# A change to a kernel

A Trainium2 kernel in raw Bass. Each change is traced through the code before it is run; then its result is given, and at the end why.

## The inputs

From the reference program:

~~~python
D_MODEL = 1024
BATCH = 1
SEQ = 512
DEPTH = 1
SB_HEADS = 8
SB_HEAD_DIM = 64
SB_WIDTH = SB_HEADS * SB_HEAD_DIM
SB_BLOCK = 128
GLA_HEADS = 4
GLA_DK = 64
GLA_DV = 128
GLA_KW = GLA_HEADS * GLA_DK
GLA_VW = GLA_HEADS * GLA_DV
GLA_RANK = 16
GLA_TAU = 16.0
GLA_CHUNK = 64
D_FF = 2816
CONV_WIDTH = 3
EPS = 1e-6
IN_SIZES = (SB_WIDTH, SB_WIDTH, SB_WIDTH,
            GLA_KW, GLA_KW, GLA_VW, GLA_VW,
            GLA_RANK,
            D_MODEL, D_MODEL)
IN_TOTAL = sum(IN_SIZES)
DEPTH_2 = 2
GRID_W = 64
POOL_WINDOWS = (2, 4, 8, 16)
N_POOL_GROUPS = 4
POOL_GROUP_DIM = D_MODEL // 8
POOL_DIM = N_POOL_GROUPS * POOL_GROUP_DIM
ATT_HEADS = 8
ATT_KV_HEADS = 2
ATT_HEAD_DIM = D_MODEL // 16
ATT_Q_DIM = ATT_HEADS * ATT_HEAD_DIM
ATT_KV_DIM = ATT_KV_HEADS * ATT_HEAD_DIM
Q_BLOCK = 128
ROPE_THETA = 10000.0
EVEN_IN_DIM = POOL_DIM + ATT_Q_DIM + 2 * ATT_KV_DIM
EVEN_MIX_DIM = POOL_DIM + ATT_Q_DIM
MLSTM_HEADS = 8
MLSTM_QK_DIM = D_MODEL // 16
N_GATES = 4 * MLSTM_HEADS
def setup_inputs(seed=0):
    out = dict(first_inputs(seed))
    for name, value in second_inputs(seed + 1).items():
        if name != "x":
            out[name + "_2"] = value
    return out
def setup_inputs(seed=0):
    import zlib
    import numpy as np
    out = dict(_drawn_inputs(seed))
    spreads = {}
    factors = {'norm_mix_g': 2.862,
     'b_gate': 8.0,
     'b_alpha': 3.321,
     'gla_norm_g': 7.572,
     'norm_ffn_g': 3.556,
     'conv_b': 8.0,
     'ev_b_pool_2': 5.955,
     'ev_q_gain_2': 8.0,
     'ev_k_gain_2': 8.0,
     'od_conv_b_2': 24.249}
    for name, (base, spread) in spreads.items():
        noise = np.random.default_rng([zlib.crc32(name.encode()), seed]).standard_normal(out[name].shape)
        drawn = base * np.exp(spread * noise) if base else spread * noise
        out[name] = __import__('jax').numpy.asarray(drawn.astype(out[name].dtype))
    for name, factor in factors.items():
        out[name] = (out[name] * factor).astype(out[name].dtype)
    return out
~~~

## The kernel

This version passes the check below. Parts that the changes do not touch are left out, as marked.

~~~python
from contextlib import ExitStack
import math
import numpy as np
import concourse.bass as bass
from concourse import mybir
F = mybir.dt.float32
R = mybir.dt.float32r
ALU = mybir.AluOpType
ACT = mybir.ActivationFunctionType
AX_X = mybir.AxisListType.X
P = 128
T = 512
# ... lines 13 to 21 left out
GLA_H, GLA_DV, GLA_C = 4, 128, 64
# ... lines 23 to 32 left out
PAR_W = _n
CST_COLS = {}
_n = 0
for _name, _w in (("ident", P), ("ntri", P), ("ones", P), ("nones", P), ("neg_strict", P), ("keep_strict", P),
                  ("gla_mask", P), ("bd64", P), ("rot", P), ("neg_fwd", P), ("neg_bwd", P)):
    CST_COLS[_name] = (_n, _w)
    _n += _w
CST_W = _n
GLA_W = T + 256
ROPE_W = 2 * T
POOL_W = 5 * T
PAD = 8
WIDTH = {"F": 2048, "T": 2048, "KV": 2048, "S": 1024, "B": 1024, "D": HALF * P}
STAGES = [("sb_q", "F", 2), ("sb_k", "F", 2), ("sb_v", "T", 2),
          ("g_q", "F", 1), ("g_k", "F", 1),
          ("g_v", "T", 2), ("g_r", "F", 2), ("g_a", "S", 1), ("gates", "F", 8), ("branch", "B", 8),
          ("out", "F", 4), ("up0", "F", HALF), ("down0", "D", KT), ("up1", "F", HALF), ("down1", "D", KT),
          ("pool_u", "F", 2), ("att_q", "F", 2), ("att_kv", "KV", 1), ("att_out", "F", 4),
          ("e_up0", "F", HALF), ("e_down0", "D", KT), ("e_up1", "F", HALF), ("e_down1", "D", KT),
          ("ml_qk", "F", 4), ("ml_v", "T", 4), ("ml_g", "S", 1), ("ml_o", "F", 4), ("ml_out", "F", 4),
          ("o_up0", "F", HALF), ("o_down0", "D", KT), ("o_up1", "F", HALF), ("o_down1", "D", KT)]
C0, KIND, COUNT = {}, {}, {}
_c = 0
for _name, _k, _cnt in STAGES:
    C0[_name], KIND[_name], COUNT[_name] = _c, _k, _cnt
    _c += _cnt
N_CHUNKS = _c
ROW0, ROWS = {}, {}
for _name, _k, _cnt in STAGES:
    ROW0[_name] = ROWS.get(WIDTH[_k], 0)
    ROWS[WIDTH[_k]] = ROW0[_name] + _cnt
ADA_N = 24
def end_of(stage):
    return C0[stage] + COUNT[stage]
def build(nc, xT, w2048, w1024, w1408, ada, par_d, cst_d, gla_d, rope_d, pool_d, outT):
    with ExitStack() as ctx:
        def sb(name, shape, dt=F):
            return ctx.enter_context(nc.sbuf_tensor(name, shape, dt))
        def sem(name):
            return ctx.enter_context(nc.semaphore(name))
        h = sb("h", [P, KT, T])
        xh, xl = sb("xh", [P, KT, T], R), sb("xl", [P, KT, T], R)
        raw = sb("raw", [P, 2, 2048])
        wh, wl = sb("wh", [P, 2, 2048], R), sb("wl", [P, 2, 2048], R)
        zh, zl = sb("zh", [P, HALF, T], R), sb("zl", [P, HALF, T], R)
        par, cst = sb("par", [P, PAR_W]), sb("cst", [P, CST_W])
        mod = sb("mod", [P, 2, 48])
        cond = sb("cond", [P, KT])
        small = sb("small", [P, 256])
        arena = sb("arena", [P, 28, T])
        pairs = ctx.enter_context(nc.psum_tensor("pairs", [P, 4, T], F))
        aux = ctx.enter_context(nc.psum_tensor("aux", [P, 4, T], F))
        def pc(name, i=0, n=1):
            return par[:, PAR_COLS[name][0] + i:PAR_COLS[name][0] + i + n]
        def pc_at(name, i):
            return par[:, bass.ds(i + PAR_COLS[name][0], 1)]
        def cm(name):
            return cst[:, CST_COLS[name][0]:CST_COLS[name][0] + CST_COLS[name][1]]
        raw_full = [sem("raw_full0"), sem("raw_full1")]
        hi_done, lo_done = sem("hi_done"), sem("lo_done")
        mm_done = sem("mm_done")
        drained = sem("drained")
        consts = sem("consts")
        x_in = [sem(f"x_in{i}") for i in range(4)]
# ... lines 97 to 103 stand in the diff
            pairs_n = (end - c) // 2
            if pairs_n > 1:
                with eng.Fori(0, pairs_n) as i:
                    body(i * 2 + c, c % 2, i * 2 + (c - c0))
                    body(i * 2 + (c + 1), (c + 1) % 2, i * 2 + (c + 1 - c0))
            elif pairs_n == 1:
                body(c, c % 2, c - c0)
                body(c + 1, (c + 1) % 2, c + 1 - c0)
            c += 2 * pairs_n
            if c < end:
                body(c, c % 2, c - c0)
        def is_static(c):
            return isinstance(c, int)
        S = {}
        def s(name):
            if name not in S:
                S[name] = sem(name)
            return S[name]
        NORM_OF = {"n_mix": 0, "n_ffn": 1, "n_final": 2, "n_e1": 3, "n_e2": 4, "n_o1": 5, "n_o2": 6}
        NORM_AFTER = {"n_mix": None, "n_ffn": "out", "n_final": "down1", "n_e1": None, "n_e2": "att_out",
                      "n_o1": "e_down1", "n_o2": "ml_out"}
        SQ_GROUPS = {"n_mix": (4, 2), "n_ffn": (4, 2), "n_final": (8, 1), "n_e1": (8, 1), "n_e2": (4, 2),
                     "n_o1": (8, 1), "n_o2": (4, 2)}
        SQ_BASE, base = {}, 0
        for name, (count, _) in SQ_GROUPS.items():
            SQ_BASE[name] = base
            base += count
        NORM_OF_STAGE = {stage: name for name, stage in NORM_AFTER.items() if stage}
        sq_zero = s("sq_zero")
        sq_done, sq_acc = s("sq_done"), s("sq_acc")
        sq_sum = s("sq_sum")
        rstd_done = s("rstd_done")
        xn_done, xh_done, x_ready = s("xn_done"), s("xh_done"), s("x_ready")
        h_final = s("h_final")
        SQ = [arena[:, 22:24, :], arena[:, 24:26, :]]
        SQ_ACC = arena[:, 26:28, :]
        RSTD = arena[:, 2, :]
        LNV = arena[:, 3, :]
        XN = arena[:, 4:6, :]
        def norm_cols(name):
            if name in ("n_mix", "n_ffn", "n_final"):
                key = {"n_mix": "norm_mix", "n_ffn": "norm_ffn", "n_final": "norm_final"}[name]
                return (lambda k: pc(key, k)), None
            layer, second = (0, 1) if name[2] == "e" else (1, 1)
            base = 0 if name[3] == "1" else 24
            return ((lambda k: mod[:, layer, base + 8 + k:base + 9 + k]),
                    (lambda k: mod[:, layer, base + k:base + k + 1]))
        def square(a, name, g, tiles, slot):
            if not (is_static(g) and g < 2):
                a.wait_ge(sq_acc, g - 1)
            a.wait_ge(consts, 32)
            a.activation(SQ[slot][:, 0:SQ_GROUPS[name][1], :], tiles, ACT.Square).then_inc(sq_done, 1)
        def square_zero(v, name):
            if NORM_OF[name]:
                v.wait_ge(sq_sum, NORM_OF[name])
            v.memset(SQ_ACC, 0.0).then_inc(sq_zero, 1)
            v.wait_ge(sq_zero, NORM_OF[name] + 1)
        def square_add(v, name, g, slot):
            w = SQ_GROUPS[name][1]
            v.wait_ge(sq_done, g + 1)
            if not (is_static(g) and g < 1):
                v.wait_ge(sq_acc, g)
            v.tensor_tensor(SQ_ACC[:, 0:w, :], SQ_ACC[:, 0:w, :], SQ[slot][:, 0:w, :], ALU.add).then_inc(sq_acc, 1)
        def norm_act(a, name):
            n = NORM_OF[name]
            if name == "n_mix":
                a.wait_ge(consts, 32)
# ... lines 171 to 176 stand in the diff
                    square(a, name, SQ_BASE[name] + k, h[:, k:k + 1, :], k % 2)
            a.preload_act_table_set("natural_log_exp_and_others")
            a.wait_ge(sq_sum, n + 1)
            a.activation(LNV, aux[:, 0, :], ACT.Ln, scale=1.0 / D, bias=pc("eps")).then_inc(s("norm_ln"), 1)
            a.wait_ge(s("norm_ln"), n + 1)
            a.activation(RSTD, LNV, ACT.Exp, scale=-0.5).then_inc(rstd_done, 1)
            if name == "n_final":
                return
            _, shift = norm_cols(name)
            m = n if n < 2 else n - 1
            for k in range(KT):
                a.wait_ge(xn_done, KT * m + k + 1)
                if shift is None:
                    a.activation(xh[:, k, :], XN[:, k % 2, :], ACT.Copy).then_inc(xh_done, 1)
                else:
                    a.activation(xh[:, k, :], XN[:, k % 2, :], ACT.Identity, bias=shift(k)).then_inc(xh_done, 1)
        def norm_pe(p, name):
            n = NORM_OF[name]
            groups, w = SQ_GROUPS[name]
            if n:
                p.wait_ge(rstd_done, n)
            p.wait_ge(consts, 32)
            p.wait_ge(sq_acc, SQ_BASE[name] + groups)
            for i in range(w):
                mm = p.matmul(aux[:, 0, :], cm("ones"), SQ_ACC[:, i, :], start=(i == 0), stop=(i == w - 1))
            mm.then_inc(sq_sum, 1)
        def norm_dve(v, name):
            n = NORM_OF[name]
            scale, shift = norm_cols(name)
            if name == "n_mix":
                square_zero(v, name)
                for i in range(4):
                    square_add(v, name, i, i % 2)
            v.wait_ge(rstd_done, n + 1)
            if name == "n_final":
                square_zero(v, "n_e1")
                for k in range(KT + 1):
                    if k < KT:
                        v.scalar_tensor_tensor(h[:, k, :], h[:, k, :], scale(k), RSTD, ALU.mult, ALU.mult
                                               ).then_inc(h_final, 1)
                    if k:
                        square_add(v, "n_e1", SQ_BASE["n_e1"] + k - 1, (k - 1) % 2)
                return
            m = n if n < 2 else n - 1
            for k in range(KT + 1):
                if k < KT:
                    if k >= 2:
                        v.wait_ge(x_ready, KT * m + k - 1)
                    v.scalar_tensor_tensor(XN[:, k % 2, :], h[:, k, :], scale(k), RSTD, ALU.mult, ALU.mult
                                           ).then_inc(xn_done, 1)
                if k:
                    v.wait_ge(xh_done, KT * m + k)
                    src, dst = XN[:, (k - 1) % 2, :], xl[:, k - 1, :]
                    hi = xh[:, k - 1, :].bitcast(F)
                    if shift is None:
                        v.tensor_tensor(dst, src, hi, ALU.subtract).then_inc(x_ready, 1)
                    else:
                        v.scalar_tensor_tensor(dst, src, shift(k - 1), hi, ALU.add, ALU.subtract
                                               ).then_inc(x_ready, 1)
        def hi_part(a, c, slot):
            a.wait_ge(raw_full[slot], c * 8 + (16 if slot == 0 else 8))
            if not (is_static(c) and c < 2):
                a.wait_ge(mm_done, c - 1)
            a.activation(wh[:, slot, :], raw[:, slot, :], ACT.Copy).then_inc(hi_done, 1)
        def linear_pe(p, stage, ready=None, norm=None):
# ... lines 242 to 245 left out
            def first(c, slot, l):
                p.wait_ge(lo_done, c + 1)
                if not (is_static(c) and c < 2):
                    p.wait_ge(drained, c - 1)
                for k in range(KT):
                    p.wait_ge(x_ready, KT * norm + k + 1)
                    for m in range(2):
                        for w, part in passes:
                            at = k * 256 + m * P
                            mm = p.matmul(pairs[:, 2 * slot + m, :], w[:, slot, at:at + P], (xh, xl)[part][:, k, :],
                                          start=(k == 0 and w is wh and part == 0), stop=(k == KT - 1 and part == 1))
                mm.then_inc(mm_done, 1)
                ada_step_pe(c, slot, l)
            def ada_step_pe(c, slot, l):
                if stage in ADA_OF:
                    ada_pe(p, l + (ADA_OF[stage] - 1), 1 - ada_slot(stage, slot), 0 if ADA_OF[stage] < ADA_N else 1)
            def body(c, slot, l):
                p.wait_ge(lo_done, c + 1)
                if not (is_static(c) and c < 2):
                    p.wait_ge(drained, c - 1)
                src = (zh, zl) if stage in ("att_out", "ml_out") else (xh, xl)
                if kind in ("F", "KV"):
                    for m in range(2 if kind == "F" else 1):
                        for k in range(KT):
                            for w, part in passes:
                                at = k * 256 + m * P
                                mm = p.matmul(pairs[:, 2 * slot + m, :], w[:, slot, at:at + P], src[part][:, k, :],
                                              start=(k == 0 and w is wh and part == 0),
                                              stop=(k == KT - 1 and part == 1))
                if kind in ("T", "KV"):
                    n = 256 if kind == "T" else P
                    for tb in range(TB):
# ... lines 278 to 281 left out
                        for k in range(KT):
                            for w, part in passes:
                                at = k * 256 + (0 if kind == "T" else P)
                                mm = p.matmul(dst, src[part][:, k, tb * P:(tb + 1) * P], w[:, slot, at:at + n],
                                              start=(k == 0 and w is wh and part == 0),
                                              stop=(k == KT - 1 and part == 1))
                if kind in ("S", "B", "D"):
                    src = (xh, xl) if kind == "S" else (zh, zl)
                    tiles = {"S": [range(KT)], "B": [range(4), range(4, 8)], "D": [range(HALF)]}[kind]
                    for m, ks in enumerate(tiles):
                        for k in ks:
                            for w, part in passes:
                                mm = p.matmul(pairs[:, 2 * slot + m, :], w[:, slot, k * P:(k + 1) * P],
                                              src[part][:, k, :],
                                              start=(k == ks[0] and w is wh and part == 0),
# ... lines 297 to 299 left out
            if norm is None:
                chunk_loop(p, stage, body)
            else:
                chunk_loop(p, stage, first, hi=1)
                chunk_loop(p, stage, body, lo=1)
        def hi_only(a, stage):
            last = 1 if end_of(stage) == N_CHUNKS else 0
            norm = NORM_OF_STAGE.get(stage)
            def body(c, slot, l):
                hi_part(a, c + 1, 1 - slot)
                if norm:
                    w = SQ_GROUPS[norm][1]
                    a.wait_ge(drained, c + 1)
                    square(a, norm, l + SQ_BASE[norm], h[:, bass.ds(l * w, w), :], slot)
            chunk_loop(a, stage, body, hi=COUNT[stage] - last)
        def drain_copy(v, stage, dst, scale=1.0):
            def body(c, slot, l):
# ... lines 317 to 320 left out
                v.tensor_scalar(dst(l), src, scale, None, ALU.mult).then_inc(drained, 1)
            chunk_loop(v, stage, body)
        def drain_residual(v, stage, gate=None):
            def body(c, slot, l):
                v.wait_ge(mm_done, c + 1)
                if KIND[stage] == "D":
                    tile = h[:, bass.ds(l, 1), :]
                    if gate is None:
                        v.tensor_tensor(tile, pairs[:, 2 * slot:2 * slot + 1, :], tile, ALU.add).then_inc(drained, 1)
                    else:
                        v.scalar_tensor_tensor(tile, pairs[:, 2 * slot:2 * slot + 1, :], gate(l), tile,
                                               ALU.mult, ALU.add).then_inc(drained, 1)
                elif gate is None:
                    tile = h[:, bass.ds(l * 2, 2), :]
                    v.tensor_tensor(tile, pairs[:, 2 * slot:2 * slot + 2, :], tile, ALU.add).then_inc(drained, 1)
                else:
# ... lines 337 to 340 left out
                    ins.then_inc(drained, 1)
# ... lines 342 to 345 left out
            if norm:
                square_zero(v, norm)
                chunk_loop(v, stage, body, hi=1)
                chunk_loop(v, stage, body_add, lo=1)
                last = COUNT[stage] - 1
                square_add(v, norm, SQ_BASE[norm] + last, (C0[stage] + last) % 2)
            else:
                chunk_loop(v, stage, body)
        UP_N = {"up0": 0, "up1": 1, "e_up0": 2, "e_up1": 3, "o_up0": 4, "o_up1": 5}
# ... lines 355 to 361 left out
        def up_act(a, stage):
            first = stage in ("up0", "up1")
            n0 = UP_N[stage] * HALF
            def body(c, slot, l):
                hi_part(a, c + 1, 1 - slot)
# ... lines 367 to 375 left out
                a.wait_ge(consts, 32)
                a.activation(zh[:, bass.ds(l, 1), :], HID[:, slot:slot + 1, :], ACT.Copy).then_inc(hid_hi, 1)
            chunk_loop(a, stage, body)
        def up_dve(v, stage):
            first = stage in ("up0", "up1")
            n0 = UP_N[stage] * HALF
            half = HALF if stage in ("up1",) else 0
            def body(c, slot, l):
                f = l + n0
                if stage in ADA_OF:
                    ada_dve(v, l + ADA_OF[stage], ada_slot(stage, slot))
# ... lines 387 to 401 left out
                v.tensor_tensor(zl[:, bass.ds(l, 1), :], HID[:, slot:slot + 1, :],
                                zh[:, bass.ds(l, 1), :].bitcast(F), ALU.subtract).then_inc(drained, 1)
            chunk_loop(v, stage, body)
# ... lines 405 to 408 left out
        ADA_OF = {"up0": 2, "up1": 2 + HALF, "e_up0": ADA_N + 2, "e_up1": ADA_N + 2 + HALF}
        def ada_load(sp, A, slot):
            if not (is_static(A) and A < 2):
                sp.wait_ge(ada_acc_done, A - 1)
            sp.dma_start(ada_raw[:, slot, :], ada[bass.ds(A, 1), :, :].rearrange("a p n -> p (a n)")
                         ).then_inc(ada_full[slot], 16)
        def ada_dve(v, A, slot):
            v.wait_ge(ada_full[slot], A * 8 + (16 if slot == 0 else 8))
            if not (is_static(A) and A < 2):
                v.wait_ge(ada_sum, A - 1)
            acc = ada_acc[:, slot, :]
            v.tensor_scalar(acc, ada_raw[:, slot, 0:256], cond[:, 0:1], None, ALU.mult).then_inc(ada_step, 1)
            for k in range(1, KT):
                v.wait_ge(ada_step, A * (KT - 1) + k)
                v.scalar_tensor_tensor(acc, ada_raw[:, slot, k * 256:(k + 1) * 256], cond[:, k:k + 1], acc,
                                       ALU.mult, ALU.add).then_inc(ada_step if k < KT - 1 else ada_acc_done, 1)
        def ada_pe(p, A, slot, layer):
            p.wait_ge(ada_acc_done, A + 1)
            for m in range(2):
                mm = p.matmul(aux[:, 1, bass.ds((A - layer * ADA_N) * 2 + m, 1)], ada_acc[:, slot, m * P:(m + 1) * P],
                              cm("ones")[:, 0:1], start=True, stop=True)
            mm.then_inc(ada_sum, 1)
# ... lines 431 to 433 left out
        def mod_dve(v, layer):
            v.wait_ge(ada_sum, ADA_N * (layer + 1))
            v.tensor_tensor(mod[:, layer, :], aux[:, 1, 0:48], pc("ada_b", 48 * layer, 48), ALU.add
                            ).then_inc(mod_done, 1)
            v.wait_ge(mod_done, 2 * layer + 1)
            two = mod[:, layer, :].rearrange("p (a b) -> p a b", a=2)[:, :, 8:16]
# ... lines 440 to 449 left out
        z_hi, z_lo = sem("z_hi"), sem("z_lo")
        SB_N = SB_H * TB
        def sb_pe(p):
            p.wait_ge(drained, end_of("sb_v"))
# ... lines 454 to 471 left out
            def pv(n):
# ... lines 473 to 475 left out
                if n % (2 * TB) == 0 and n:
                    p.wait_ge(z_lo, n // (2 * TB))
# ... lines 478 to 512 left out
        def sb_dve(v):
            def out_lo(pr):
                v.wait_ge(z_hi, pr + 1)
                v.tensor_tensor(zl[:, pr, :], aux[:, 3, :], zh[:, pr, :].bitcast(F), ALU.subtract).then_inc(z_lo, 1)
# ... lines 517 to 556 left out
        def gla_pe(p):
            p.wait_ge(drained, end_of("g_a"))
# ... lines 559 to 608 left out
        def gla_act(a):
            a.wait_ge(drained, end_of("g_r"))
# ... lines 611 to 638 left out
        def gla_dve(v):
# ... lines 640 to 672 left out
            for n, (j, c) in enumerate(STEPS):
# ... lines 674 to 676 left out
                for r in (0, 64):
# ... lines 678 to 681 left out
                    else:
                        end = c * GLA_C + GLA_C - 1
                        ins = v.scalar_tensor_tensor(new, G_S[r:r + 64, j, c, :], G_EQ[r:r + 64, j, end:end + 1],
# ... lines 685 to 687 left out
            for hd in range(GLA_H):
                v.wait_ge(g_rs, hd + 1)
                if hd >= 2:
                    v.wait_ge(z_lo, 4 + hd - 1)
# ... lines 692 to 697 left out
                v.tensor_tensor(zl[:, 4 + hd, :], t, zh[:, 4 + hd, :].bitcast(F), ALU.subtract).then_inc(z_lo, 1)
# ... lines 699 to 703 left out
        def gates_dve(v):
            def body(c, slot, l):
# ... lines 706 to 709 left out
                ins.then_inc(drained, 1)
            chunk_loop(v, "gates", body)
        def gates_act(a):
            def body(c, slot, l):
                hi_part(a, c + 1, 1 - slot)
                a.wait_ge(drained, c + 1)
                a.wait_ge(consts, 32)
                tile = GATE[:, bass.ds(l * 2, 2), :]
                a.activation(tile, tile, ACT.Sigmoid).then_inc(gate_done, 1)
            chunk_loop(a, "gates", body)
        def branch_dve(v):
            v.wait_ge(gate_done, COUNT["gates"])
            def body(c, slot, l):
# ... lines 723 to 729 left out
                v.tensor_tensor(xl[:, bass.ds(l, 1), :], BY[:, slot:slot + 1, :], xh[:, bass.ds(l, 1), :].bitcast(F),
                                ALU.subtract).then_inc(drained, 1)
            chunk_loop(v, "branch", body)
        def branch_act(a):
            def body(c, slot, l):
                hi_part(a, c + 1, 1 - slot)
                a.wait_ge(br_y, l + 1)
                a.wait_ge(consts, 32)
                a.activation(xh[:, bass.ds(l, 1), :], BY[:, slot:slot + 1, :], ACT.Copy).then_inc(br_hi, 1)
            chunk_loop(a, "branch", body)
# ... lines 740 to 788 left out
        def pool_out_dve(v):
            for g in range(5):
# ... lines 791 to 794 left out
                if g:
                    v.wait_ge(z_hi, 8 + g)
                    v.tensor_tensor(zl[:, g - 1, :], UP[:, g - 1, PAD:PAD + T], zh[:, g - 1, :].bitcast(F),
                                    ALU.subtract).then_inc(z_lo, 1)
# ... lines 799 to 810 left out
        def att_pe(p):
# ... lines 812 to 837 left out
            def values(hd):
                r = (hd % 2) * 64
                p.wait_ge(e_tc, TB * (hd + 1))
                if hd % 2 == 0 and hd:
                    p.wait_ge(z_lo, 12 + hd // 2)
# ... lines 843 to 854 left out
        def att_act(a):
            for x in range(5):
                if x == 0:
                    a.wait_ge(drained, end_of("att_kv"))
# ... lines 859 to 889 left out
        def att_dve(v):
# ... lines 891 to 914 left out
            def out_lo(pr):
                v.wait_ge(z_hi, 12 + pr + 1)
                v.tensor_tensor(zl[:, 4 + pr, :], aux[:, 3, :], zh[:, 4 + pr, :].bitcast(F), ALU.subtract
                                ).then_inc(z_lo, 1)
# ... lines 919 to 937 left out
        def conv5_dve(v):
# ... lines 939 to 943 left out
            def body(c, slot, l):
# ... lines 945 to 947 left out
                v.tensor_scalar(pads[:, :, 2:T + 2], pairs[:, 2 * slot:2 * slot + 2, :], 1.0, None, ALU.mult
                                ).then_inc(drained, 1)
                v.wait_ge(drained, c + 1)
# ... lines 951 to 965 left out
            chunk_loop(v, "ml_qk", body)
# ... lines 967 to 972 left out
        def gate_rows_dve(v):
            def body(c, slot, l):
# ... lines 975 to 978 left out
                v.tensor_scalar(rows["gf"][0:GROW, :], b[64:64 + GROW, :], pc("gate_b", 1)[64:64 + GROW], -1.0,
                                ALU.add, ALU.mult).then_inc(drained, 1)
            chunk_loop(v, "ml_g", body)
        def scans_dve(v):
            v.wait_ge(drained, end_of("ml_g"))
# ... lines 984 to 1040 left out
        def ml_pe(p):
            p.wait_ge(drained, end_of("ml_g"))
# ... lines 1043 to 1045 left out
            for hd in range(ML_H):
# ... lines 1047 to 1059 left out
                for i in range(TB):
                    for d in range(2):
                        (lo, hi), _, _ = span(d, i)
                        p.wait_ge(k_s, 8 * hd + 2 * i + d + 1)
                        e = ME[:, 2 * d + i % 2, lo:hi]
                        p.matmul(pairs[:, d, lo:hi], MV[:, i, hd * P:(hd + 1) * P], e, start=(i == 0),
                                 stop=(i == TB - 1), skip_group_check=True)
                        p.matmul(pairs[:, 2 + d, lo:hi], cm("ones"), e, start=(i == 0), stop=(i == TB - 1),
# ... lines 1068 to 1076 left out
        def ml_act(a):
            for hd in range(ML_H):
# ... lines 1079 to 1083 left out
                for i in range(TB):
                    for d in range(2):
                        _, (dlo, dhi), (lo, hi) = span(d, i)
# ... lines 1087 to 1092 left out
                        if hi > lo:
                            a.activation(e[:, lo:hi], M_EM[:, d, lo:hi], ACT.Exp,
# ... lines 1095 to 1112 left out
        def ml_dve(v):
            for hd in range(ML_H):
                def diag(i, d):
                    _, (lo, hi), _ = span(d, i)
# ... lines 1117 to 1119 left out
                        v.wait_ge(k_e, step - 3)
                    v.scalar_tensor_tensor(M_DG[:, (step % 4) * P:(step % 4 + 1) * P], M_EM[:, d, lo:hi],
                                           M_UT[:, i, hd + 32 * d:hd + 32 * d + 1], cm("neg_fwd" if d == 0 else
                                                                                      "neg_bwd"),
                                           ALU.add, ALU.add).then_inc(k_dg, 1)
                for i in range(TB):
                    for d in range(2):
                        (lo, hi), _, _ = span(d, i)
                        step = 8 * hd + 2 * i + d
                        diag(i, d)
                        v.wait_ge(k_e, step + 1)
                        v.wait_ge(k_z, 4 * hd + i + 1)
                        e = ME[:, 2 * d + i % 2, lo:hi]
                        v.scalar_tensor_tensor(e, aux[:, i % 2, lo:hi], SB_D ** -0.5, e, ALU.mult, ALU.mult
                                               ).then_inc(k_s, 1)
                for d in range(2):
                    v.wait_ge(k_emx, 2 * hd + d + 1)
                    v.wait_ge(k_pv, 8 * hd + 7 + d)
                    den = pairs[:, 2 + d, :]
                    em = M_EM[:, d, :]
                    v.tensor_tensor(em, den, em, ALU.max).then_inc(k_dm, 1)
                    v.wait_ge(k_dm, 4 * hd + 2 * d + 1)
                    v.scalar_tensor_tensor(em, den, -1.0, em, ALU.mult, ALU.max).then_inc(k_dm, 1)
                for d in range(2):
                    v.wait_ge(k_r, 2 * hd + d + 1)
                    v.tensor_tensor(M_H[:, d, :], pairs[:, d, :], M_EM[:, d, :], ALU.mult).then_inc(k_h, 1)
                v.wait_ge(k_h, 2 * hd + 2)
                v.tensor_tensor(M_H[:, 0, :], M_H[:, 0, :], M_H[:, 1, :], ALU.add).then_inc(k_hs, 1)
                v.wait_ge(k_mr, hd + 1)
                if hd % 2 == 0 and hd:
                    v.wait_ge(k_keep, hd // 2)
                dst = MQK[:, 4 + hd // 2, :] if hd % 2 else M_HOLD
                v.scalar_tensor_tensor(dst, M_H[:, 0, :], pc("head_gain", hd), M_HS, ALU.mult, ALU.mult
                                       ).then_inc(k_hn, 1)
                if hd % 2:
                    v.tensor_copy(MQK[:, hd // 2, :], M_HOLD).then_inc(k_keep, 1)
        OSIG = arena[:, 16:20, :]
        OV = arena[:, 20:24, :]
        o_sig, o_val = sem("o_sig"), sem("o_val")
        def ml_o_act(a):
            def body(c, slot, l):
                hi_part(a, c + 1, 1 - slot)
                a.wait_ge(mm_done, c + 1)
                a.activation(OSIG[:, 2 * slot:2 * slot + 2, :], pairs[:, 2 * slot:2 * slot + 2, :], ACT.Sigmoid
                             ).then_inc(o_sig, 1)
                a.wait_ge(o_val, l + 1)
                a.wait_ge(consts, 32)
                a.activation(zh[:, bass.ds(l * 2, 2), :], OV[:, 2 * slot:2 * slot + 2, :], ACT.Copy).then_inc(z_hi, 1)
            chunk_loop(a, "ml_o", body)
        def ml_o_dve(v):
            v.wait_ge(k_keep, ML_H // 2)
            def body(c, slot, l):
                v.wait_ge(o_sig, l + 1)
                for m in range(2):
                    ins = v.tensor_tensor(OV[:, 2 * slot + m:2 * slot + m + 1, :], MQK[:, bass.ds(l + 4 * m, 1), :],
                                          OSIG[:, 2 * slot + m:2 * slot + m + 1, :], ALU.mult)
                ins.then_inc(o_val, 1)
                v.wait_ge(z_hi, l + (16 + 1))
                v.tensor_tensor(zl[:, bass.ds(l * 2, 2), :], OV[:, 2 * slot:2 * slot + 2, :],
                                zh[:, bass.ds(l * 2, 2), :].bitcast(F), ALU.subtract).then_inc(drained, 1)
            chunk_loop(v, "ml_o", body)
        block = ctx.enter_context(nc.Block())
        streams = {2048: w2048, 1024: w1024, HALF * P: w1408}
        def gate_col(layer, base):
# ... lines 1184 to 1207 stand in the diff
                    sp.dma_start(raw[:, slot, 0:w], streams[w][bass.ds(l + ROW0[stage], 1), :, :]
# ... lines 1209 to 1215 stand in the diff
            sp.wait_ge(stored, 16 * KT)
        @block.gpsimd
        def _(g):
            for stage, kind, _ in STAGES:
                w = WIDTH[kind]
                def body(c, slot, l):
                    g.wait_ge(hi_done, c + 1)
                    g.tensor_tensor(wl[:, slot, 0:w], raw[:, slot, 0:w], wh[:, slot, 0:w].bitcast(F), ALU.subtract
                                    ).then_inc(lo_done, 1)
# ... lines 1225 to 1231 stand in the diff
            for stage in ("sb_q", "sb_k", "sb_v"):
                hi_only(a, stage)
            sb_act(a)
            for stage in ("g_q", "g_k", "g_v", "g_r", "g_a"):
                hi_only(a, stage)
            gla_act(a)
            gates_act(a)
            branch_act(a)
            hi_only(a, "out")
            norm_act(a, "n_ffn")
            for i in range(2):
                up_act(a, f"up{i}")
                hi_only(a, f"down{i}")
            a.wait_ge(drained, end_of("up1"))
            a.dma_start(ROPE[:, :, :], rope_d.rearrange("p (a t) -> p a t", t=T)).then_inc(rope_in, 16)
            a.dma_start(POOLC[:, :, :], pool_d.rearrange("p (a t) -> p a t", t=T)).then_inc(pool_in, 16)
            norm_act(a, "n_final")
            norm_act(a, "n_e1")
            for stage in ("pool_u", "att_q", "att_kv"):
                hi_only(a, stage)
            pool_out_act(a)
            att_act(a)
            hi_only(a, "att_out")
            norm_act(a, "n_e2")
            for i in range(2):
                up_act(a, f"e_up{i}")
                hi_only(a, f"e_down{i}")
            norm_act(a, "n_o1")
            hi_only(a, "ml_qk")
            a.wait_ge(m_conv, 40)
            a.activation(MQK, MQK, ACT.Silu).then_inc(m_silu, 1)
            for stage in ("ml_v", "ml_g"):
                hi_only(a, stage)
            a.preload_act_table_set("natural_log_exp_and_others")
            scans_act(a)
            ml_act(a)
            ml_o_act(a)
            hi_only(a, "ml_out")
            norm_act(a, "n_o2")
            for i in range(2):
                up_act(a, f"o_up{i}")
                hi_only(a, f"o_down{i}")
        @block.vector
        def _(v):
            norm_dve(v, "n_mix")
            drain_copy(v, "sb_q", lambda l: SBQ[:, bass.ds(l * 2, 2), :], SB_D ** -0.5)
            drain_copy(v, "sb_k", lambda l: SBK[:, bass.ds(l * 2, 2), :])
            drain_copy(v, "sb_v", lambda l: SBV[:, :, bass.ds(l * 256, 256)])
            sb_dve(v)
            drain_copy(v, "g_q", lambda l: GQ, SB_D ** -0.5)
            drain_copy(v, "g_k", lambda l: GK)
            drain_copy(v, "g_v", lambda l: GV[:, :, bass.ds(l * 256, 256)])
            drain_copy(v, "g_r", lambda l: GR[:, bass.ds(l * 2, 2), :])
            def low_rank(c, slot, l):
                v.wait_ge(mm_done, c + 1)
                v.tensor_copy(G_A[0:16, :], pairs[0:16, 2 * slot, :]).then_inc(drained, 1)
            chunk_loop(v, "g_a", low_rank)
# ... lines 1289 to 1303 stand in the diff
                    mod_dve(v, 0)
                drain_residual(v, f"down{i}")
            norm_dve(v, "n_final")
            v.wait_ge(mod_done, 2)
            norm_dve(v, "n_e1")
            v.wait_ge(x_ready, KT * 3)
            v.memset(UP[:, :, 0:PAD], 0.0)
            v.memset(UP[:, :, PAD + T:UW], 0.0).then_inc(u_zero, 1)
            v.wait_ge(u_zero, 1)
            drain_copy(v, "pool_u", lambda l: UP[:, bass.ds(l * 2, 2), PAD:PAD + T])
            v.wait_ge(drained, end_of("pool_u"))
            pool_dve(v)
            drain_copy(v, "att_q", lambda l: AQ[:, bass.ds(l * 2, 2), :])
            def kv(c, slot, l):
                v.wait_ge(mm_done, c + 1)
                v.tensor_copy(AK, pairs[:, 2 * slot, :])
                v.tensor_copy(AV, pairs[:, 2 * slot + 1, :].rearrange("p (b n) -> p b n", n=P)).then_inc(drained, 1)
# ... lines 1321 to 1330 stand in the diff
                    mod_dve(v, 1)
                drain_residual(v, f"e_down{i}", gate_col(0, 40))
            v.wait_ge(mod_done, 4)
            norm_dve(v, "n_o1")
            conv5_dve(v)
            drain_copy(v, "ml_v", lambda l: MV[:, :, bass.ds(l * 256, 256)])
            gate_rows_dve(v)
            scans_dve(v)
            ml_dve(v)
            ml_o_dve(v)
            drain_residual(v, "ml_out", gate_col(1, 16))
            norm_dve(v, "n_o2")
            for i in range(2):
                up_dve(v, f"o_up{i}")
                drain_residual(v, f"o_down{i}", gate_col(1, 40))
        @block.tensor
        def _(p):
            norm_pe(p, "n_mix")
            linear_pe(p, "sb_q", norm=0)
            linear_pe(p, "sb_k")
            linear_pe(p, "sb_v")
            sb_pe(p)
            for stage in ("g_q", "g_k", "g_v", "g_r", "g_a"):
                linear_pe(p, stage)
            gla_pe(p)
# ... lines 1356 to 1363 stand in the diff
                    ada_pe(p, ADA_N - 1, (ADA_N - 1) % 2, 0)
                linear_pe(p, f"down{i}", (drained, end_of(f"up{i}")))
            norm_pe(p, "n_final")
            norm_pe(p, "n_e1")
            linear_pe(p, "pool_u", norm=2)
            linear_pe(p, "att_q")
            linear_pe(p, "att_kv")
# ... lines 1371 to 1378 stand in the diff
                    ada_pe(p, 2 * ADA_N - 1, 1, 1)
                linear_pe(p, f"e_down{i}", (drained, end_of(f"e_up{i}")))
            norm_pe(p, "n_o1")
            linear_pe(p, "ml_qk", norm=4)
            linear_pe(p, "ml_v")
            linear_pe(p, "ml_g")
            scans_pe(p)
            ml_pe(p)
            p.wait_ge(k_hn, ML_H)
            linear_pe(p, "ml_o")
            linear_pe(p, "ml_out", (drained, end_of("ml_o")))
            norm_pe(p, "n_o2")
            for i in range(2):
                linear_pe(p, f"o_up{i}", norm=5 if i == 0 else None)
                linear_pe(p, f"o_down{i}", (drained, end_of(f"o_up{i}")))
def chunks_of(w, cols):
    k, n = w.shape
    return np.ascontiguousarray(w.reshape(k // P, P, n // cols, cols).transpose(2, 1, 0, 3)).reshape(
        n // cols, P, k // P * cols)
def constant_matrices():
    r = np.arange(P)
    s_, t_ = r[:, None], r[None, :]
    rot = np.zeros((P, P), np.float32)
    rot[r[1::2], r[0::2]] = -1.0
    rot[r[0::2], r[1::2]] = 1.0
    mats = {
        "ident": s_ == t_, "ntri": -1.0 * (s_ >= t_), "ones": np.ones((P, P)), "nones": -np.ones((P, P)),
        "neg_strict": NEG * (s_ >= t_), "keep_strict": s_ < t_,
        "gla_mask": (s_ <= t_) & (s_ // GLA_C == t_ // GLA_C), "bd64": s_ // 64 == t_ // 64, "rot": rot,
        "neg_fwd": NEG * (s_ > t_), "neg_bwd": NEG * (s_ < t_),
    }
    return np.concatenate([np.asarray(mats[n], np.float32) for n in CST_COLS], axis=1)
def rope_tables():
    t = np.arange(T)
    inv = np.float32(10000.0) ** (-np.arange(16, dtype=np.float32) / np.float32(16))
    ang = np.concatenate([(t // 64).astype(np.float32)[:, None] * inv, (t % 64).astype(np.float32)[:, None] * inv],
                         axis=1)
    rows = [np.tile(np.repeat(f(ang).T, 2, axis=0), (2, 1)) for f in (np.cos, np.sin)]
    return np.concatenate(rows, axis=1).astype(np.float32)
def pool_reciprocals():
    t = np.arange(T)
    rows = []
    for w in (2, 4, 8, 16):
        lo, hi = np.clip(t - w // 2, 0, T), np.clip(t + w - w // 2, 0, T)
        rows.append(np.float32(1.0) / (hi - lo).astype(np.float32))
    return np.broadcast_to(np.concatenate(rows)[None], (P, 4 * T)).astype(np.float32)
def lay_out(i):
    f32 = np.float32
    w_in = i["w_in"][0]
    at = np.cumsum([0, 512, 512, 512, 256, 256, 512, 512, 16, 1024, 1024])
    cut = lambda n: w_in[:, at[n]:at[n + 1]]
    def pad_cols(w, places):
        out = np.zeros((w.shape[0], P), f32)
        for (a, b), place in places:
            out[:, place:place + b - a] = w[:, a:b]
        return out
    def paired(a, g):
        k = a.shape[0]
        return np.concatenate([a.reshape(k, -1, 1, P), g.reshape(k, -1, 1, P)], axis=2).reshape(k, -1)
    od = i["od_w_in_2"][0]
    ev = i["ev_w_in_2"][0]
    gate_places = [((0, 8), 0), ((16, 24), 32), ((8, 16), 64), ((24, 32), 96)]
    half = HALF * P
    s = {
        "sb_q": cut(0), "sb_k": cut(1), "sb_v": cut(2), "g_q": cut(3), "g_k": cut(4), "g_v": cut(5), "g_r": cut(6),
        "g_a": pad_cols(cut(7), [((0, 16), 0)]), "gates": w_in[:, at[8]:at[10]],
        "branch": np.concatenate([i["w_branch_sb"][0], i["w_branch_gla"][0]]), "out": i["w_out"][0],
        "pool_u": ev[:, 0:512], "att_q": ev[:, 512:1024], "att_kv": ev[:, 1024:1280], "att_out": i["ev_w_out_2"][0],
# ... lines 1447 to 1466 left out
    par = {
# ... lines 1468 to 1480 left out
    arrays = {
# ... lines 1482 to 1485 left out
        "par": cat([par[n] for n in PAR_COLS]), "cst": constant_matrices(), "gla": cat([reset, alpha]),
# ... lines 1487 to 1500 left out
~~~

## The check

Each version is built for the chip and then run in the instruction-level simulator with its race detector on. The run must end, and the outputs must be finite and agree with the reference within bounds. A version can fail by a data race, a semaphore race, a deadlock, NaN or inf, wrong values, a read of memory that it has not written, or a refusal by the build. The simulator fills memory that was never written with NaN and refuses most reads of bytes that still belong to an earlier tile. The race detector takes semaphore waits and drains, with what follows from them, as order. Queue order serves between TensorE's matmuls and transposes, except in the row-tile case below; on another engine it does not order a compute instruction's write after an earlier compute instruction's read, whatever the distance. It also counts as data races, when nothing orders them, two engines on one PSUM bank and 32-partition quadrant, reads included; two matmuls from different row tiles of one tiling mode into one bank and quadrant; and two Pool instructions in which different Q7 cores both read or both write the same 16 partitions, the cores being counted from each operand's start partition. A wait on an engine's compute instruction covers its earlier compute instructions. Most reads of SBUF or PSUM bytes last written under another tensor's name are refused, padding included.

## Change 1, to the kernel above

~~~diff
--- before.py
+++ after.py
@@ -97,7 +97,7 @@
         stored = sem("stored")
         def chunk_loop(eng, stage, body, lo=0, hi=None):
             c0 = C0[stage]
-            c, end = c0 + lo, c0 + (COUNT[stage] if hi is None else hi)
+            c, end = c0 + lo, c0 + min(COUNT[stage], COUNT[stage] if hi is None else hi)
             while c < end and c < 2:
                 body(c, c % 2, c - c0)
                 c += 1
@@ -171,6 +171,7 @@
                 for i in range(4):
                     a.wait_ge(x_in[i], 16)
                     square(a, name, i, h[:, 2 * i:2 * i + 2, :], i % 2)
+                hi_part(a, 0, 0)
             elif name == "n_e1":
                 for k in range(KT):
                     a.wait_ge(h_final, k + 1)
@@ -1184,24 +1185,16 @@
             return lambda i: mod[:, layer, bass.ds(i + base, 1)]
         @block.sync
         def _(sp):
+            sp.dma_start(par[:, :], par_d).then_inc(consts, 16)
+            sp.dma_start(cst[:, :], cst_d).then_inc(consts, 16)
             for i in range(4):
                 sp.dma_start(h[:, 2 * i:2 * i + 2, :], xT[:, 2 * i * T:(2 * i + 2) * T]
                              .rearrange("p (k t) -> p k t", t=T)).then_inc(x_in[i], 16)
-            sp.dma_start(par[:, :], par_d).then_inc(consts, 16)
-            sp.dma_start(cst[:, :], cst_d).then_inc(consts, 16)
             for stage, kind, _ in STAGES:
                 w = WIDTH[kind]
                 if stage == "g_q":
                     sp.wait_ge(drained, end_of("sb_q"))
                     sp.dma_start(G_CST[:, 0:GLA_W], gla_d).then_inc(gla_in, 16)
-                if stage in ("up0", "e_up0"):
-                    layer = 0 if stage == "up0" else 1
-                    if layer == 0:
-                        sp.wait_ge(drained, end_of("branch"))
-                    else:
-                        sp.wait_ge(z_lo, 16)
-                    for A in (ADA_N * layer, ADA_N * layer + 1):
-                        ada_load(sp, A, A % 2)
                 def body(c, slot, l):
                     if not (is_static(c) and c < 2):
                         sp.wait_ge(lo_done, c - 1)
@@ -1209,7 +1202,16 @@
                                  .rearrange("a p n -> p (a n)")).then_inc(raw_full[slot], 16)
                     if stage in ADA_OF:
                         ada_load(sp, l + ADA_OF[stage], ada_slot(stage, slot))
-                chunk_loop(sp, stage, body)
+                chunk_loop(sp, stage, body, hi=2)
+                if stage in ("out", "att_out"):
+                    layer = 0 if stage == "out" else 1
+                    if layer == 0:
+                        sp.wait_ge(drained, end_of("branch"))
+                    else:
+                        sp.wait_ge(z_lo, 16)
+                    for A in (ADA_N * layer, ADA_N * layer + 1):
+                        ada_load(sp, A, A % 2)
+                chunk_loop(sp, stage, body, lo=2)
             for k in range(KT):
                 sp.wait_ge(drained, C0["o_down1"] + k + 1)
                 sp.dma_start(outT[:, k * T:(k + 1) * T], h[:, k, :]).then_inc(stored, 16)
@@ -1225,7 +1227,6 @@
                 chunk_loop(g, stage, body)
         @block.scalar
         def _(a):
-            hi_part(a, 0, 0)
             a.wait_ge(consts, 32)
             a.activation(cond[:, :], pc("c", 0, KT), ACT.Silu).then_inc(s("cond_done"), 1)
             norm_act(a, "n_mix")
@@ -1289,15 +1290,15 @@
             gla_dve(v)
             gates_dve(v)
             branch_dve(v)
+            v.wait_ge(s("cond_done"), 1)
+            for A in range(2):
+                ada_dve(v, A, A)
             drain_residual(v, "out")
             norm_dve(v, "n_ffn")
             for i in range(2):
                 ins = v.memset(apad[i][:, 0:2], 0.0)
             ins.then_inc(s("pad_zero"), 1)
             v.wait_ge(s("pad_zero"), 1)
-            v.wait_ge(s("cond_done"), 1)
-            for A in range(2):
-                ada_dve(v, A, A)
             for i in range(2):
                 up_dve(v, f"up{i}")
                 if i == 1:
@@ -1321,10 +1322,10 @@
             chunk_loop(v, "att_kv", kv)
             pool_out_dve(v)
             att_dve(v)
+            for A in (ADA_N, ADA_N + 1):
+                ada_dve(v, A, A % 2)
             drain_residual(v, "att_out", gate_col(0, 16))
             norm_dve(v, "n_e2")
-            for A in (ADA_N, ADA_N + 1):
-                ada_dve(v, A, A % 2)
             for i in range(2):
                 up_dve(v, f"e_up{i}")
                 if i == 1:
@@ -1356,8 +1357,8 @@
             linear_pe(p, "gates")
             linear_pe(p, "branch", (z_lo, 8))
             linear_pe(p, "out", (drained, end_of("branch")))
+            ada_pe(p, 0, 0, 0)
             norm_pe(p, "n_ffn")
-            ada_pe(p, 0, 0, 0)
             for i in range(2):
                 linear_pe(p, f"up{i}", norm=1 if i == 0 else None)
                 if i == 1:
@@ -1371,8 +1372,8 @@
             pool_pe(p)
             att_pe(p)
             linear_pe(p, "att_out", (z_lo, 16))
+            ada_pe(p, ADA_N, 0, 1)
             norm_pe(p, "n_e2")
-            ada_pe(p, ADA_N, 0, 1)
             for i in range(2):
                 linear_pe(p, f"e_up{i}", norm=3 if i == 0 else None)
                 if i == 1:
~~~

### Trace

1. Hunks in order.
   - `chunk_loop`: `end` becomes `c0 + min(COUNT[stage], ...)`.
   - `norm_act`: `hi_part(a, 0, 0)` now follows the four n_mix squares (raw and wh slot 0, `raw_full[0]`, `hi_done`).
   - sync: `par` and `cst` load before `h`. The ada preload leaves `up0`/`e_up0`. Each stage is split into `hi=2` and `lo=2`, with the preload between them for `out`/`att_out`.
   - scalar: the leading `hi_part` goes.
   - vector: `ada_dve` for 0, 1 and 24, 25 moves before the residual drains.
   - tensor: `ada_pe` for 0 and 24 moves before `norm_pe`.

2. Can the moved `hi_part(0)` starve a neighbour? ACT's squares need `x_in` and `consts`, both supplied by unconditional SP loads. GpSimd waits `hi_done >= 1` and PE waits `lo_done >= 1`, while ACT reaches `hi_part` before its wait on `sq_sum`. SP has loaded chunks 0 and 1 without waits. No cycle arises; `hi_done` keeps chunk order.

3. Reordered constants: `consts` reaches 32 only with both DMAs complete, and every printed wait on it is 32. That closes it.

4. The split for two chunks, `sb_q` (c0=0): with `hi=2`, end=2 and the static while runs bodies 0 and 1. With `lo=2`, c=2, end=2, pairs_n=0 and nothing runs. For `sb_k` (c0=2): `hi=2` gives pairs_n=1, bodies 2 and 3; `lo=2` gives none.

5. Larger counts. `gates`, 8: the first call issues l=0, 1; the second has end-c=6, pairs_n=3, a Fori over l=2..7. `up0`, HALF (1408/128 = 11): after l=0, 1 there are 9 left, so four pairs cover l=2..9 and one tail covers l=10. Each chunk is issued once with slot c%2.

6. Count 1, `g_q`: C0 = 2+2+2 = 6. The first call has end = 6+min(1,2) = 7, pairs_n = 1//2 = 0, and the tail `if c < end` runs body(6, 0, 0). Does the second call do nothing? It has c = 6+2 = 8, end = 6+min(1,1) = 7. `while c < end` is false. `pairs_n = (end - c) // 2` = (-1)//2 = -1 in Python, since floor division rounds down. Neither branch runs, but `c += 2 * pairs_n` gives c = 6. Then `if c < end` is 6 < 7, so body(6, 0, 0) runs again. Chunk 6 is therefore loaded twice.

7. Effect of the duplicate. Both copies wait only `lo_done >= 5`, then write `raw[:, 0, 0:2048]` and add 16 to `raw_full[0]`. No wait on `raw_full[0]` stands between them on SP. The Trainium skill's DMA page says that two DMAs through the same engine or queue are not ordered, and only the completion semaphore gives the order. Two writes of the same bytes are unordered.

8. Readers of the same slot: ACT's `hi_part` for c=6 waits `raw_full[0] >= 6*8+16 = 64`. Chunks 0, 2, 4 give 48, and the first copy gives 64, so ACT reads raw slot 0 while the second copy may be writing. GpSimd's `wl` subtraction reads the same bytes after `hi_done >= 7` only. Identical contents may keep values right here, but the accesses are still unordered. The wait for 64 can also be met by a mixture of the two DMAs' increments, a semaphore race as well.

9. Follow-on: `g_k` is chunk 7 in slot 1 and duplicates likewise. After `g_q`, `raw_full[0]` is 80, and chunk 8's wait is 8*8+16 = 80, met without chunk 8's own load. Stale weights could then be used. `g_a`, `att_kv` and `ml_g` repeat the pattern.

10. Moved ada work: at `out`, SP has already issued out chunks 0 and 1, then waits for branch drains and loads A=0, 1. DVE reaches `ada_dve` after `branch_dve`, so the loads are available without needing an `out` drain. PE's `ada_pe(0)` needs `ada_acc_done >= 1`, set by DVE earlier. No cycle is seen. The addresses of `ada_raw` and `ada_acc` are in left-out lines, so overlap cannot be tested.

11. Forecast: the earliest certain fault is the second SP load of chunk 6 into raw slot 0, unordered with the first load and with ACT's read. The semaphore ambiguity accompanies it, but the write overlap arises as soon as the second DMA is issued, before any dependent wait. A data race is the likelier first report; wrong values or a semaphore race rank behind.

Verdict before the run: it fails with a data race (chance of passing: 3 in 100).

### Result

The version failed with a data race.

~~~text
RaceCondition: Single-core race (core 0)
WRITE(raw) without proper synchronization with prior op WRITE(raw) that updates raw_full0 to 64, but this WRITE only waited on raw_full0 >= 48. Both are SDMA packets (numbered per (queue, engine) ring, over the whole run, in the order their producers registered them): prior is packets on HWDGE queue of SP (qSPDynamicHW) engines 0,1,2,3,4,5,6,7,8,9,10,11,12,13,14,15 (#13 on engine 0); current is packets on HWDGE queue of SP (qSPDynamicHW) engines 0,1,2,3,4,5,6,7,8,9,10,11,12,13,14,15 (#14 on engine 0): same ring (engine 0), but no packet from #13 up to (not including) #14 carries DMB or WB, and [cut]
Prior Instruction I-71 :  SP DMACopy wait:S[lo_done]>=5 out=[dt.float32@raw_set:[[4096, 128], [1, 2048]]] in=[dt.float32@in_w2048_set+1572864:[[2048, 128], [1, 2048]]] queue=qSPDynamicHW mode=Copy oob_is_err=True cce_op=AluOpType.bypass single_packet=False ant_dge_precooked=True  update:S[raw_full0]+=16
Current Instruction I-73 :  SP DMACopy wait:S[lo_done]>=5 out=[dt.float32@raw_set:[[4096, 128], [1, 2048]]] in=[dt.float32@in_w2048_set+1572864:[[2048, 128], [1, 2048]]] queue=qSPDynamicHW mode=Copy oob_is_err=True cce_op=AluOpType.bypass single_packet=False ant_dge_precooked=True  update:S[raw_full0]+=16
~~~

## Trying a fix

Step 6 found it. I-71 is chunk 6 from `hi=2`, lifting `raw_full0` to 64; I-73 is its copy from `lo=2`, with the same input offset and `lo_done` wait. Clamping `pairs_n` in `chunk_loop` mends every one-chunk stage. The message is cut after "DMB or WB".

~~~diff
--- before.py
+++ after.py
@@ -102,5 +102,5 @@
                 body(c, c % 2, c - c0)
                 c += 1
-            pairs_n = (end - c) // 2
+            pairs_n = max(0, (end - c) // 2)
             if pairs_n > 1:
                 with eng.Fori(0, pairs_n) as i:
~~~

For `g_q` the second call keeps c = 8 against end = 7, so nothing runs and `raw_full0` stays at 64 until chunk 8. `g_k`, `g_a`, `att_kv` and `ml_g` follow suit; nonnegative ranges are unchanged. The remaining risk is the earlier ada work: `ada_raw` and `ada_acc` may likely share arena space with values still in use, but their places are left out. The printed waits on `drained` and `z_lo` make a pass likely. Chance of passing: 83 in 100.

The patched version passed the check.

The pass confirms that the clamp in `chunk_loop` removes the second load. This cures the fault in all five one-chunk stages, since SP issues the loads of each of them through that loop; the patched version was not run on a chip. Nothing of the change is given up, and no other printed place needs mending. The forecast's "may likely share arena space" guesses at left-out lines; the pass shows no such fault in the simulator.

## Why change 1 failed

The deciding rule, in the Trainium skill's DMA page and in the message, is that a shared queue does not order two DMA writes of the same bytes; the first one's completion must be waited for. Before the change no such pair existed: SP called `chunk_loop` once for each stage, without `lo`, and the only printed `lo` was 1, on the tensor and vector engines, on stages with at least two chunks.

A chip would likely be harmed too (not run): the duplicate's bytes are equal, but its extra counts release chunk 8's reader early.

The trace in hindsight. The verdict before the run was right, by the real cause. Steps 6, 7 and 8 decided it and hold. Step 2 is incomplete: squares 2 and 3 also wait for `sq_acc` 1 and 2, which the vector engine's `square_add` supplies. Step 9's early release of chunk 8 recounts correctly, but no run shows it; the patched version has no duplicate load and so lacks it. Step 10 left the `ada_raw` and `ada_acc` addresses open because their lines are left out. The pass of the patched version, which keeps the moved ada work, shows no fault there in the simulator.

To carry over. When a helper loop is newly called with a start offset on every stage, run it for a stage shorter than that offset: a negative span with floor division can step the index back and issue a load twice.
